# Hybrid stack of SSM, attention, FFN and gated-MLP layers, streamed weights

A Trainium2 kernel in raw Bass, and a series of changes to it. Each change is traced through the code, then its result is given.

SP streams weight units of 1024 words per partition into a ring of four `raw` slots. ScalarE copies each unit into `whi`, GpSimd subtracts to obtain the remainder in `wlo`, and TensorE forms the high and low products of `mm3` in PSUM. ScalarE and VectorE evacuate PSUM and do the convolution, SSM, attention, gating, normalisation and residual steps, with `xres` holding the running residual. Everything is ordered by explicit counting semaphores: `raw_in`, `w_hi`, `w_lo` and `unit_done` for the ring, and one counter or more for each stage, such as `dts`, `gt_sq`, `sq_done` and `res_add`.

## The inputs

The reference program's inputs, by name, type and shape:

~~~text
x: float32 [1, 512, 1024]
sc_ssm_w_in: float32 [1, 1024, 5648]
sc_conv_w: float32 [1, 3, 1024]
ssm_conv_w: float32 [1, 4, 1536]
ssm_conv_b: float32 [1, 1536]
ssm_dt_bias: float32 [1, 16]
ssm_a_log: float32 [1, 16]
ssm_d: float32 [1, 16]
ssm_norm_g: float32 [1, 1024]
sc_ssm_w_out: float32 [1, 2048, 1024]
fox_w_in: float32 [1, 1024, 3088]
fox_b_f: float32 [1, 16]
fox_w_out: float32 [1, 1024, 1024]
ffn_w_up: float32 [2, 1024, 5632]
ffn_conv_w: float32 [2, 3, 5632]
ffn_conv_b: float32 [2, 5632]
ffn_w_down: float32 [2, 2816, 1024]
ln_mix_g: float32 [2, 1024]
ln_mix_b: float32 [2, 1024]
ln_ffn_g: float32 [2, 1024]
ln_ffn_b: float32 [2, 1024]
c_2: float32 [1, 1024]
ada_w_2: float32 [2, 1024, 6144]
ada_b_2: float32 [2, 6144]
norm1_g_2: float32 [2, 1024]
norm2_g_2: float32 [2, 1024]
attn_w_qkv_2: float32 [1, 1024, 1536]
attn_q_norm_g_2: float32 [1, 64]
attn_k_norm_g_2: float32 [1, 64]
attn_w_o_2: float32 [1, 1024, 1024]
gmlp_w_in_2: float32 [1, 1024, 6144]
gmlp_b_in_2: float32 [1, 6144]
gmlp_ln_g_2: float32 [1, 3072]
gmlp_ln_b_2: float32 [1, 3072]
gmlp_w_s_2: float32 [1, 16, 128, 128]
gmlp_b_s_2: float32 [1, 16, 128]
gmlp_w_out_2: float32 [1, 3072, 1024]
mlp_w_in_2: float32 [2, 1024, 4096]
mlp_w_out_2: float32 [2, 4096, 1024]
~~~

## The kernel

This version passes the check below. Parts that the changes do not touch are left out, as marked.

~~~python
from contextlib import ExitStack
import numpy as np
import concourse.bass as bass
from concourse import mybir
F32 = mybir.dt.float32
F32R = mybir.dt.float32r
ALU = mybir.AluOpType
ACT = mybir.ActivationFunctionType
AX = mybir.AxisListType
P = 128
T = 512
NT = T // P
D = 1024
KD = D // P
HALF = 512
UNIT = 1024
RING = 4
D_FF = 2816
NFF = D_FF // P
HEADS = 16
HD = 64
SSM_XBC = 1536
GM_HALF = 3072
NGM = GM_HALF // P
GM_GROUPS = 16
GM_GW = GM_HALF // GM_GROUPS
MLP = 4096
NMLP = MLP // P
ALPHA = 4 ** 0.25
LN_EPS = 1e-5
EPS = 1e-6
KB = 256
LEAD = 3
SC_B, SC_C, SC_H, ZCOL = 0, D, 2 * D, 3 * D
XBC_COL = 4 * D
DT_COL = 4 * D + SSM_XBC
UNITS = [("xbc", 12), ("scp", 16), ("scb", 8), ("z", 8), ("out0", 16), ("up0", 44), ("dn0", 22),
# ... lines 38 to 44 left out
TOTAL_UNITS = _n
NUNITS = dict(UNITS)
END = {k: U0[k] + NUNITS[k] for k in U0}
JIT = [("out0", 8), ("dn0", 11), ("fo", 4), ("dn1", 11), ("o", 4), ("md0", 16), ("go", 12), ("md1", 16)]
PAIRS = dict(JIT)
# ... lines 50 to 74 left out
def build(nc, a, out):
    with ExitStack() as ctx:
        build_in(ctx, nc, a, out)
def build_in(ctx, nc, a, out):
    def sb(name, shape, dt=F32):
        return ctx.enter_context(nc.sbuf_tensor(name, shape, dt))
    base = (nc.sbuf_base + 31) // 32 * 32
    slab_words = (nc.sbuf_usable_end - base) // 4 // 8 * 8
    ctx.enter_context(nc.sbuf_tensor("slab", [P, slab_words], F32))
    cursor = [base]
    def at(name, shape, offset, dt=F32):
        return nc.alloc_sbuf_tensor_at(name, shape, dt, offset=offset)
    def take(name, shape, dt=F32):
        words = int(np.prod(shape[1:]))
        t = at(name, shape, cursor[0], dt)
        cursor[0] += (4 * words + 31) // 32 * 32
        assert cursor[0] <= base + 4 * slab_words, (name, cursor[0] - base - 4 * slab_words)
        return t
# ... lines 93 to 103 left out
    ARENA = 86 * KB
    take("arena", [P, ARENA])
    def arena(name, shape, kb):
        assert kb * KB + int(np.prod(shape[1:])) <= ARENA, name
        return at(name, shape, arena_at + 1024 * kb)
    def scratch(name, shape, kb):
        assert kb * KB + int(np.prod(shape[1:])) <= 32 * KB, name
        return at(name, shape, xt_at + 1024 * kb)
    def actmem(name, shape, kb):
        assert kb * KB + int(np.prod(shape[1:])) <= 16 * KB, name
        return at(name, shape, act_at + 1024 * kb)
    consts = take("consts", [P, 4, P])
    ident, tri, ones, cmask = (consts[:, i] for i in range(4))
    NTAB = 6
# ... lines 118 to 132 left out
    ps = ctx.enter_context(nc.psum_tensor("ps", [P, 8, 512], F32))
# ... lines 134 to 163 left out
    ADA_N = 6 * D // 4
# ... lines 165 to 197 left out
    def sem(name):
        return ctx.enter_context(nc.semaphore(name))
# ... lines 200 to 214 left out
    sc_h, sc_step, scb_done, z_done = sem("sc_h"), sem("sc_step"), sem("scb_done"), sem("z_done")
    dts, dta = sem("dt_dve"), sem("dt_act")
    tok_tp, tok_ev_a, tok_ev_d = sem("tok_tp"), sem("tok_ev_act"), sem("tok_ev_dve")
    cums_mm, ssd_g, ssd_r, ssd_d, ssd_e, ssd_cbm, ssd_m, ssd_x, ssd_mm, ssd_y, ssd_prev = (
        sem(n) for n in ("cums_mm", "ssd_g", "ssd_r", "ssd_d", "ssd_e", "ssd_cbm", "ssd_m", "ssd_x", "ssd_mm",
                         "ssd_y", "ssd_prev"))
    gt_u, gt_sq, gt_std, gt_r, gt_n, gt_tp, gt_ev = (
        sem(n) for n in ("gate_u", "gate_sq", "gate_std", "gate_r", "gate_n", "gate_tp", "gate_ev"))
    ff_act, ff_dve = sem("ff_act"), sem("ff_dve")
# ... lines 224 to 240 left out
    def rows(ap):
        return ap.rearrange("(c p) -> c p", p=P)
    blocks = [[("scw", a["sc_conv_w"][0].rearrange("k (c p) -> (k c) p", p=P), 24),
               ("ssmw", a["ssm_conv_w"][0].rearrange("k (c p) -> (k c) p", p=P), 48),
# ... lines 245 to 247 left out
    for i in range(2):
# ... lines 249 to 253 left out
        blocks.append([(f"cw{i}_2u", cw[2, 0], 22), (f"cw{i}_2g", cw[2, 1], 22), (f"cb{i}u", cb[0], 22),
                       (f"cb{i}g", cb[1], 22), (f"lnf{i}g", rows(a["ln_ffn_g"][i]), 8),
                       (f"lnf{i}b", rows(a["ln_ffn_b"][i]), 8),
                       [("gbin", rows(a["gmlp_b_in_2"][0, 0:GM_HALF]), 24),
                        ("glng", rows(a["gmlp_ln_g_2"][0]), 24)][i]])
    blocks.append([("adab", a["ada_b_2"].rearrange("l (c p) -> (l c) p", p=P), 96),
# ... lines 260 to 269 left out
    def col(name, i=0):
        if isinstance(i, int):
            return tab[:, TAB[name] + i:TAB[name] + i + 1]
        return tab[:, bass.ds(i + TAB[name], 1)]
    def kview(w):
        return w.rearrange("(c p) n -> p c n", p=P)
    w_in0, w_out0 = kview(a["sc_ssm_w_in"][0]), kview(a["sc_ssm_w_out"][0])
    w_fox, w_fo = kview(a["fox_w_in"][0]), kview(a["fox_w_out"][0])
    w_up = [kview(a["ffn_w_up"][i]) for i in range(2)]
    w_dn = [kview(a["ffn_w_down"][i]) for i in range(2)]
    w_qkv, w_o = kview(a["attn_w_qkv_2"][0]), kview(a["attn_w_o_2"][0])
    w_gin, w_gout = kview(a["gmlp_w_in_2"][0]), kview(a["gmlp_w_out_2"][0])
    w_mi = [kview(a["mlp_w_in_2"][i]) for i in range(2)]
    w_mo = [kview(a["mlp_w_out_2"][i]) for i in range(2)]
    w_ada = [a["ada_w_2"][i].rearrange("(k p) (m n) -> p k m n", p=P, m=4) for i in range(2)]
    def run(eng, n, body):
        q, r = divmod(n, RING)
        if q > 1:
            with eng.Fori(0, q) as i:
                for j in range(RING):
                    body(i * RING + j, j)
        else:
            for j in range(q * RING):
                body(j, j)
        for j in range(r):
            body(q * RING + j, j)
    def wait_raw(eng, start, e, j):
        s = (start + j) % RING
        if isinstance(e, int):
            eng.wait_ge(raw_in[s], 16 * ((start + e) // RING + 1))
        else:
            eng.wait_ge(raw_in[s], (e - j) * 4 + 16 * ((start + j) // RING + 1))
    def sp_value(sp, x):
        if isinstance(x, int):
            return x
        v = sp.snap(x)
        sp.lower_val(v * 4)
        return v
    def f_src(sp, w, c0, e):
        return w[:, :, bass.ds(sp_value(sp, e * P + c0), P)]
    def f_dst(s):
        return raw[:, s].rearrange("p (k n) -> p k n", k=KD)
    def t_dst(s):
        return raw[:, s].rearrange("p (k n) -> p k n", k=2)
    def t_src(sp, w, pair, c0):
        return w[:, bass.ds(sp_value(sp, pair * 2), 2), c0:c0 + HALF]
    def sp_load(sp, start, e, j, src, dst):
        u = start + e
        s = (start + j) % RING
        if not isinstance(u, int):
            sp.wait_ge(w_lo, e + (start - RING + 1))
        elif u >= RING:
            sp.wait_ge(w_lo, u - RING + 1)
        sp.dma_start(dst, src).then_inc(raw_in[s], 16)
    def sp_f(sp, name, w, c0, n=None, off=0):
        start, n = U0[name] + off, n or NUNITS[name]
        if start == 0:
            for e in range(RING):
                sp_load(sp, 0, e, e, f_src(sp, w, c0, e), f_dst(e))
            start, n, c0 = RING, n - RING, c0 + RING * P
        run(sp, n, lambda e, j: sp_load(sp, start, e, j, f_src(sp, w, c0, e), f_dst((start + j) % RING)))
    def sp_pairs(sp, name, w, c_even, c_odd, n):
        start = U0[name]
        def body(i):
            for j in range(RING):
                c0 = (c_even, c_odd)[j % 2] + (j // 2) * P
                s = (start + j) % RING
                at_col = sp_value(sp, i * (2 * P) + c0)
                sp.wait_ge(w_lo, i * RING + (start + j - RING + 1))
                sp.dma_start(f_dst(s), w[:, :, bass.ds(at_col, P)]).then_inc(raw_in[s], 16)
        with sp.Fori(0, n // RING) as i:
            body(i)
    def sp_t(sp, name, w, pairs, cols):
        for h, c0 in enumerate(cols):
            start = U0[name] + h * pairs
            run(sp, pairs, lambda e, j: sp_load(sp, start, e, j, t_src(sp, w, e, c0), t_dst((start + j) % RING)))
    block = ctx.enter_context(nc.Block())
    @block.sync
    def _(sp):
        sp_f(sp, "xbc", w_in0, XBC_COL)
        sp_pairs(sp, "scp", w_in0, SC_C, SC_H, 16)
        sp_f(sp, "scb", w_in0, SC_B)
        sp_t(sp, "z", w_in0, 4, [ZCOL, ZCOL + HALF])
        sp_t(sp, "out0", w_out0, 8, [0, HALF])
        sp_pairs(sp, "up0", w_up[0], D_FF, 0, 44)
        sp_t(sp, "dn0", w_dn[0], 11, [0, HALF])
        sp_f(sp, "fqk", w_fox, 0)
        sp_t(sp, "fv", w_fox, 4, [2 * D, 2 * D + HALF])
        sp_t(sp, "fo", w_fo, 4, [0, HALF])
        sp_pairs(sp, "up1", w_up[1], D_FF, 0, 44)
        sp_t(sp, "dn1", w_dn[1], 11, [0, HALF])
        sp_t(sp, "qkv", w_qkv, 4, [D, 0, HALF])
        sp_t(sp, "o", w_o, 4, [0, HALF])
        sp_f(sp, "mu0", w_mi[0], 0)
        sp_t(sp, "md0", w_mo[0], 16, [0, HALF])
        sp_f(sp, "gu", w_gin, 0)
        start = U0["gv"]
        with sp.Fori(0, 6) as h:
            for j in range(4):
                s = (start + j) % RING
                at_col = sp_value(sp, h * HALF + GM_HALF)
                sp.wait_ge(w_lo, h * 4 + (start + j - RING + 1))
                sp.dma_start(t_dst(s), w_gin[:, 2 * j:2 * j + 2, bass.ds(at_col, HALF)]).then_inc(raw_in[s], 16)
        sp_t(sp, "go", w_gout, 12, [0, HALF])
        sp_f(sp, "mu1", w_mi[1], 0)
        sp_t(sp, "md1", w_mo[1], 16, [0, HALF])
        sp.wait_ge(res_add, 64)
        sp.dma_start(out[0].rearrange("(t p) d -> p t d", p=P), xres[:]).then_inc(out_in, 16)
        sp.wait_ge(out_in, 16)
    @block.gpsimd
    def _(pool):
        with pool.Fori(0, TOTAL_UNITS // RING) as i:
            for j in range(RING):
                pool.wait_ge(w_hi, i * RING + (j + 1))
                pool.tensor_tensor(wlo[:, j], raw[:, j], whi[:, j].bitcast(F32), ALU.subtract).then_inc(w_lo, 1)
    LAST = TOTAL_UNITS
    def act_whi(act, start, e, j):
        u, s = start + e, (start + j) % RING
        if isinstance(u, int) and u >= LAST:
            return
        wait_raw(act, start, e, j)
        if not isinstance(u, int):
            act.wait_ge(unit_done, e + (start - RING + 1))
        elif u >= RING:
            act.wait_ge(unit_done, u - RING + 1)
        act.activation(whi[:, s], raw[:, s], ACT.Copy).then_inc(w_hi, 1)
    AHEAD = 3
    def bank_f(j):
        return 4 + j % 4
    def act_params(act):
        n = [0]
        def load(dst, src, s):
            act.dma_start(dst, src).then_inc(s, 16)
            n[0] += 16
# ... lines 404 to 412 left out
    TAB_LOADS = 16 * len(loads)
    def act_table(act):
        act.wait_ge(tab_tp, 1)
        act.activation(tab[:, 0:4 * P], ps[:, 0, :], ACT.Copy).then_inc(tab_ready, 1)
        act.wait_ge(tab_tp, 2)
        act.activation(tab[:, 4 * P:6 * P], ps[:, 1, 0:2 * P], ACT.Copy).then_inc(tab_ready, 1)
        act.wait_ge(tab_ready, 2)
        act.activation(ccol[:], tab[:, TAB["c"]:TAB["c"] + KD], ACT.Silu).then_inc(prep, 1)
        act.wait_ge(small_in, 16 * 5)
        act.activation(wf_hi_t[:], wf_raw[:], ACT.Copy).then_inc(wf_hi, 1)
    def act_xt(act, q, scale, bias):
        for k in range(KD):
            act.wait_ge(xt_tp, KD * q + k + 1)
            if k >= 2:
                act.wait_ge(xt_lo, KD * q + k - 1)
            if scale is None:
                act.activation(xf[:, k % 2], ps[:, k % 4], ACT.Copy).then_inc(xt_ev, 1)
            else:
                act.activation(xf[:, k % 2], ps[:, k % 4], ACT.Identity, scale=scale(k), bias=bias(k)).then_inc(xt_ev, 1)
    def act_xbc(act):
        S = U0["xbc"]
        def unit(e, j):
            b = j % 2
            act_whi(act, S + AHEAD, e, j)
            act.wait_ge(unit_done, e + (S + 1))
            act.activation(cv0[:, b], ps[:, bank_f(j)], ACT.Identity, scale=col("ssmw", e + 36 if isinstance(e, int) else e + 36),
                           bias=col("ssmb", e)).then_inc(xbc_aff, 1)
            act.wait_ge(xbc_conv, e * 3 + 3)
            dst = xbcT[:, e:e + 1] if isinstance(e, int) else xbcT[:, bass.ds(e, 1)]
            act.activation(dst, cv0[:, b:b + 1], ACT.Silu).then_inc(xbc_silu, 1)
        run(act, 12, unit)
    def act_soft(act, s_dve, s_act):
        act.wait_ge(s_dve, 3)
        act.activation(sm[:, 3], sm[:, 2], ACT.Exp, scale=-1.0).then_inc(s_act, 1)
        act.wait_ge(s_dve, 4)
        act.activation(sm[:, 7], sm[:, 4], ACT.Ln).then_inc(s_act, 1)
    def act_scp(act):
        S = U0["scp"]
        with act.Fori(0, 4) as i:
            for j in range(RING):
                act_whi(act, S + AHEAD, i * RING + j, j)
                if j % 2:
                    act.wait_ge(unit_done, i * RING + (S + j + 1))
                    act.wait_ge(sc_step, i * 8 + (4 * (j // 2) + 1))
                    act.activation(hb[:, j // 2], ps[:, bank_f(j)], ACT.Copy).then_inc(sc_h, 1)
    def act_plain(act, name):
        S, n = U0[name], NUNITS[name]
        run(act, n, lambda e, j: act_whi(act, S + AHEAD, e, j))
    def act_z(act):
        S = U0["z"]
        for e in range(9):
            if e < 8:
                act_whi(act, S + AHEAD, e, e % 4)
            if e and e % 4 == 0:
                h = e // 4 - 1
                act.wait_ge(unit_done, S + 4 * h + 4)
                for t in range(NT):
                    act.activation(zs[:, t, h * HALF:(h + 1) * HALF], ps[:, 4 * h + t], ACT.Silu).then_inc(z_done, 1)
    def act_ssd(act):
        for g in range(0, 12, 2):
            t, r = divmod(g, 3)
            act.wait_ge(tok_tp, g + 1)
            if r < 2:
                act.activation(xs_tok[:, t, r * HALF:(r + 1) * HALF], ps[:, g % 4], ACT.Copy).then_inc(tok_ev_a, 1)
            else:
                act.activation(b_tok[:, t], ps[:, g % 4, 0:256], ACT.Copy).then_inc(tok_ev_a, 1)
        act.wait_ge(dts, 15)
        act.activation(sm[:, 12], sm[:, 15], ACT.Exp).then_inc(dta, 1)
        act.activation(sm[:, 13], sm[:, 11], ACT.Exp).then_inc(dta, 1)
        act.activation(sm[:, 14], ps[:, 1, 64:128].rearrange("p (c h) -> p c h", c=NT), ACT.Exp).then_inc(dta, 1)
        for c in range(NT):
            act.wait_ge(ssd_d, 2 * c + 2)
            act.activation(mbuf[:], mbuf[:], ACT.Exp).then_inc(ssd_e, 1)
        for t in range(NT):
            act.wait_ge(gt_u, t + 1)
            for g in range(2):
                if t or g:
                    act.wait_ge(gt_sq, 2 * t + g)
                act.activation(ssd_sq[:], y_tok[:, t, g * HALF:(g + 1) * HALF], ACT.Square,
                               accum_out=sumsq[:, t, g:g + 1]).then_inc(gt_sq, 1)
        act.wait_ge(gt_sq, 8)
        act.activation(mv[:], sumsq[:], ACT.Sqrt, scale=1.0 / HALF, bias=eps_ln[:, 0:1]).then_inc(gt_std, 1)
        for k in range(KD):
            act.wait_ge(gt_tp, k + 1)
            act.activation(ya_yb[:, 8 + k], ps[:, k % 4], ACT.Copy, scale=col("normg", k)).then_inc(gt_ev, 1)
    def act_jit(act, name, src, after_h0=None, last=False):
        H, S, A = PAIRS[name], U0[name], A0[name]
        def split(m0, e, j, k0):
            k = k0 + e
            x = src[:, 2 * k:2 * k + 2] if isinstance(k, int) else src[:, bass.ds(e * 2 + 2 * k0, 2)]
            act.activation(ahi[:, (m0 + j) % 2], x, ACT.Copy).then_inc(a_hi, 1)
        def step(m0, k0, e, j, whi_too=True):
            if whi_too:
                act_whi(act, S + m0 + 1, e, j)
            act.wait_ge(unit_done, e + (S + m0 - 1))
            split(m0, e, j, k0)
        split(0, 0, 0, 0)
        split(1, 0, 0, 1)
        run(act, H - 2, lambda e, j: step(2, 2, e, j))
        for e in range(3):
            step(H + e, e, 0, 0)
# ... lines 514 to 516 left out
        if n:
            run(act, n, lambda e, j: step(H + 3, 3, e, j))
        if last:
            step(2 * H - 1, H - 1, 0, 0, whi_too=False)
        else:
            act_whi(act, S + 2 * H + 1, 0, 0)
            act_whi(act, S + 2 * H + 2, 0, 0)
    def act_ln(act, q, name, g_ap, b_ap):
        act.wait_ge(unit_done, END[name])
        act.dma_start(gb[:, 0], g_ap.to_broadcast([P, D])).then_inc(gb_in, 16)
        act.dma_start(gb[:, 1], b_ap.to_broadcast([P, D])).then_inc(gb_in, 16)
        act.wait_ge(aggr_done, NT * (q + 1))
        act.activation(std[:], mv[:, :, 1], ACT.Sqrt, bias=eps_ln[:, 0:1]).then_inc(std_done, 1)
    def act_ffn(act, L):
        S, FA, FD = U0[f"up{L}"], 66 * L, 110 * L
        for lo, hi, ada in ((0, 8, True), (8, 11, False)):
            with act.Fori(lo, hi) as i:
                for b in range(2):
# ... lines 535 to 539 left out
                    if ada:
                        for s in range(2):
                            act.wait_ge(ada_acc, i * 4 + (36 * L + 2 * b + s + 3))
                            act.dma_start(adaraw[s][:], w_ada[L][:, bass.ds(i, 1), 2 * b + s]).then_inc(ada_in[s], 16)
                    act.wait_ge(ff_dve, i * 10 + (FD + 5 * b + 2))
                    act.activation(gs[:, b], gt[:, b], ACT.Silu).then_inc(ff_act, 1)
# ... lines 546 to 549 left out
    def act_fox_qk(act):
        S = U0["fqk"]
        for k0, dst, scale in ((0, qh, HD ** -0.5), (8, kh, 1.0)):
            def unit(e, j):
                act_whi(act, S + k0 + AHEAD, e, j)
                act.wait_ge(unit_done, e + (S + k0 + 1))
                for b in range(2):
                    r = slice(64 * b, 64 * b + 64)
                    d = dst[r, 2 * e + b:2 * e + b + 1] if isinstance(e, int) else dst[r, bass.ds(e * 2 + b, 1)]
                    act.activation(d, ps[r, bank_f(j):bank_f(j) + 1], ACT.Copy, scale=scale).then_inc(fqk_ev, 1)
            run(act, 8, unit)
    def act_attn(act, A, ptb, causal):
        B = 64 * A
        for n in range(64 + LEAD):
            if n < 64:
                N = (n % 4 + 1) * P if causal else T
                act.wait_ge(at_max, B + n + 1)
                if n >= 3:
                    act.wait_ge(at_tp, B + n - 2)
                act.activation(pbuf[:, n % 3, 0:N], ps[:, n % 3, 0:N], ACT.Exp, bias=rowst[:, 0, n:n + 1],
                               accum_out=rowst[:, 1, n:n + 1]).then_inc(at_exp, 1)
            m = n - LEAD
            if m >= 0:
                h, i = divmod(m, 4)
                c = i + 1 if causal else NT
                act.wait_ge(at_tp, B + m + 1)
                if i == 0 and h >= 2:
                    act.wait_ge(at_pv, 16 * A + h - 1)
                act.activation(ptb[:, h % 2, 0:c, i * P:(i + 1) * P],
                               ps[:, 3 + m % 2, 0:c * P].rearrange("p (c q) -> p c q", c=c), ACT.Copy).then_inc(at_pt, 1)
    def act_square(act, s, h, tiles_ready):
        for t in range(NT):
            tiles_ready(t)
            if t:
                act.wait_ge(sq_done, 8 * s + 4 * h + t)
            act.activation(junk[:, h * HALF:(h + 1) * HALF], xres[:, t, h * HALF:(h + 1) * HALF], ACT.Square,
                           accum_out=sumsq[:, t, h:h + 1]).then_inc(sq_done, 1)
    def act_rms(act, s):
        act.wait_ge(aggr_done, 16 + s + 1)
        act.activation(std[:], mv[:, :, 0], ACT.Sqrt, scale=1.0 / D, bias=eps_ln[:, 1:2]).then_inc(std_done, 1)
    def act_qkv(act):
        S = U0["qkv"]
        act.dma_start(cs[:], a["cs"].rearrange("(t p) a d -> p t a d", p=P)).then_inc(qkg_in, 16)
        act.dma_start(qkg[:, 0], a["attn_q_norm_g_2"].to_broadcast([P, HD])).then_inc(qkg_in, 16)
        act.dma_start(qkg[:, 1], a["attn_k_norm_g_2"].to_broadcast([P, HD])).then_inc(qkg_in, 16)
        for e in range(13):
            if e < 12:
                act_whi(act, S + AHEAD, e, e % 4)
            if e and e % 4 == 0:
                hh = e // 4 - 1
                nh = 4 if hh == 0 else 8
                act.wait_ge(unit_done, S + 4 * hh + 4)
                if hh:
# ... lines 603 to 621 left out
    def act_gate(act, s):
        act.wait_ge(gate_mm, s + 1)
        act.activation(gate[:], ps[:, 4:6], ACT.Copy).then_inc(gate_ev, 1)
    def act_mlp(act, L):
        S = U0[f"mu{L}"]
        def unit(e, j):
            act_whi(act, S + AHEAD, e, j)
            act.wait_ge(unit_done, e + (S + 1))
            v = e + (32 * L - 1)
            if not isinstance(v, int) or v > 0:
                act.wait_ge(mlp_done, v)
            act.activation(relu[:, j % 2], ps[:, bank_f(j)], ACT.Relu).then_inc(relu_done, 1)
# ... lines 634 to 638 left out
    def act_gu(act):
        S = U0["gu"]
        def unit(e, j):
            act_whi(act, S + AHEAD, e, j)
            act.wait_ge(unit_done, e + (S + 1))
            d = uT[:, e:e + 1] if isinstance(e, int) else uT[:, bass.ds(e, 1)]
            act.activation(d, ps[:, bank_f(j):bank_f(j) + 1], ACT.Gelu, bias=col("gbin", e)).then_inc(gu_ev, 1)
        run(act, 24, unit)
    def act_gv(act):
        S = U0["gv"]
        def load_bias(hh):
            if hh >= 2:
                act.wait_ge(gv_add, 4 * (hh - 1))
            c0 = GM_HALF + hh * HALF
            act.dma_start(bb[:, hh % 2], a["gmlp_b_in_2"][:, c0:c0 + HALF].to_broadcast([P, HALF])
                          ).then_inc(bb_in[hh % 2], 16)
        load_bias(0)
# ... lines 656 to 671 left out
        act.wait_ge(gv_aggr, 4)
        act.activation(std[:], mv[:, :, 1], ACT.Sqrt, bias=eps_ln[:, 1:2]).then_inc(gv_std, 1)
        for b in range(4):
            act.wait_ge(ws_tp, b + 1)
# ... lines 676 to 741 left out
            def squares(h, r=r, s=s):
                act_square(act, s + 1, h, lambda t: act.wait_ge(res_add, 8 * r + 4 * h + t + 1))
# ... lines 744 to 750 left out
    def dve_xt(dve, q):
        for k in range(KD):
            dve.wait_ge(xt_ev, KD * q + k + 1)
            dve.tensor_copy(xhi[:, k], xf[:, k % 2]).then_inc(xt_hi, 1)
            dve.wait_ge(xt_hi, KD * q + k + 1)
            dve.tensor_tensor(xlo[:, k], xf[:, k % 2], xhi[:, k].bitcast(F32), ALU.subtract).then_inc(xt_lo, 1)
    def dve_xbc(dve):
        with dve.Fori(0, 3) as i:
# ... lines 759 to 767 left out
    def dve_soft(dve, s_dve, s_act, base_mm, bias, positive, dst):
        n = [0]
        def step(ins):
            ins.then_inc(s_dve, 1)
            n[0] += 1
            dve.wait_ge(s_dve, n[0])
# ... lines 774 to 790 left out
        else:
            step(dve.scalar_tensor_tensor(dst, sm[:, 0], 0.0, sm[:, 7], ALU.min, ALU.subtract))
        return n[0]
    def dve_scp(dve):
        with dve.Fori(0, 4) as i:
            for b in range(2):
                p, y = pb[:, b:b + 1], ya_yb[:, bass.ds(i * 2 + b, 1)]
                s = i * 8 + (4 * b + 1)
                dve.wait_ge(sc_h, i * 2 + (b + 1))
                dve.tensor_tensor(p, ps[:, bank_f(2 * b):bank_f(2 * b) + 1], hb[:, b:b + 1], ALU.mult).then_inc(sc_step, 1)
                dve.wait_ge(sc_step, s + 1)
                dve.tensor_scalar(y, p, col("scw", i * 2 + (16 + b)), None, ALU.mult).then_inc(sc_step, 1)
                for k in range(2):
                    d = k + 1
                    dve.wait_ge(sc_step, s + 2 + k)
                    yd = ya_yb[:, bass.ds(i * 2 + b, 1), d:]
                    dve.scalar_tensor_tensor(yd, pb[:, b:b + 1, :T - d], col("scw", i * 2 + (8 * (1 - k) + b)), yd,
                                             ALU.mult, ALU.add).then_inc(sc_step, 1)
    def dve_scb(dve):
        S = U0["scb"]
        dve.wait_ge(sc_step, 33)
        def unit(e, j):
            dve.wait_ge(unit_done, e + (S + 1))
            y = ya_yb[:, bass.ds(e, 1)]
            dve.tensor_tensor(y, ps[:, bank_f(j):bank_f(j) + 1], y, ALU.mult).then_inc(scb_done, 1)
        run(dve, 8, unit)
    def bc_h(x):
        return x.unsqueeze(2).to_broadcast([P, 16, HD])
    def heads(x):
        return x.rearrange("p (h d) -> p h d", d=HD)
    def dve_ssd(dve):
        for g in range(1, 12, 2):
            t, r = divmod(g, 3)
            dve.wait_ge(tok_tp, g + 1)
            if r < 2:
                dve.tensor_copy(xs_tok[:, t, r * HALF:(r + 1) * HALF], ps[:, g % 4]).then_inc(tok_ev_d, 1)
            else:
                dve.tensor_copy(b_tok[:, t], ps[:, g % 4, 0:256]).then_inc(tok_ev_d, 1)
        dve.wait_ge(cums_mm, 1)
        dve.tensor_copy(sm[:, 11], ps[:, 1, 0:64].rearrange("p (c h) -> p c h", c=NT)).then_inc(dts, 1)
        dve.wait_ge(dts, 14)
        dve.tensor_tensor(sm[:, 15], ps[:, 1, 64:128].rearrange("p (c h) -> p c h", c=NT), sm[:, 11], ALU.subtract
                          ).then_inc(dts, 1)
        ny, nprev = 0, 0
        for c in range(NT):
            dt_c, adt_c, acs_c = sm[:, 9, c], sm[:, 10, c], sm[:, 11, c]
            if c:
                dve.wait_ge(ssd_y, ny)
            dve.tensor_tensor(gbuf[:], tri.unsqueeze(1).to_broadcast([P, 16, P]),
                              adt_c.unsqueeze(2).to_broadcast([P, 16, P]), ALU.mult).then_inc(ssd_g, 1)
            if c == 0:
                dve.wait_ge(tok_ev_a, 6)
                dve.wait_ge(tok_ev_d, 6)
            dve.tensor_tensor(heads(xdt[:]), heads(xs_tok[:, c]), bc_h(dt_c), ALU.mult).then_inc(ssd_x, 1)
            if c == 0:
                dve.wait_ge(dta, 6)
            dve.wait_ge(ssd_x, 2 * c + 1)
            dve.tensor_tensor(heads(xdd[:]), heads(xdt[:]), bc_h(sm[:, 12, c]), ALU.mult).then_inc(ssd_x, 1)
            dve.wait_ge(ssd_r, c + 1)
            dve.tensor_tensor(mbuf[:], ps[:, 4:8].rearrange("p b (h t) -> p (b h) t", t=P),
                              acs_c.unsqueeze(2).to_broadcast([P, 16, P]), ALU.subtract).then_inc(ssd_d, 1)
            dve.wait_ge(ssd_d, 2 * c + 1)
            dve.tensor_scalar(mbuf[:], mbuf[:], 0.0, None, ALU.min).then_inc(ssd_d, 1)
# ... lines 854 to 863 left out
            def ystep(ins):
                nonlocal ny
                ins.then_inc(ssd_y, 1)
                ny += 1
# ... lines 868 to 894 left out
        dve.wait_ge(gt_std, 1)
        dve.reciprocal(mv[:], mv[:]).then_inc(gt_r, 1)
        dve.wait_ge(gt_r, 1)
        for t in range(NT):
            for g in range(2):
                y = y_tok[:, t, g * HALF:(g + 1) * HALF]
                dve.tensor_scalar(y, y, mv[:, t, g:g + 1], None, ALU.mult).then_inc(gt_n, 1)
    def dve_jit(dve, name, src, after_h0):
        H, A = PAIRS[name], A0[name]
        def step(m0, k0, e, j):
            dve.wait_ge(a_hi, e + (A + m0 + 1))
            x = src[:, 2 * (k0 + e):2 * (k0 + e) + 2] if isinstance(e, int) else src[:, bass.ds(e * 2 + 2 * k0, 2)]
            s = (m0 + j) % 2
            dve.tensor_tensor(alo[:, s], x, ahi[:, s].bitcast(F32), ALU.subtract).then_inc(a_lo, 1)
        run(dve, H, lambda e, j: step(0, 0, e, j))
        for e in range(2):
            step(H, 0, e, e)
        after_h0()
        run(dve, H - 2, lambda e, j: step(H + 2, 2, e, j))
    def dve_ln_half(dve, r, name, h):
        dve.wait_ge(unit_done, U0[name] + (h + 1) * PAIRS[name])
        if h == 0 and r:
            dve.wait_ge(res_done, 4 * r)
        for t in range(NT):
            x = xres[:, t, h * HALF:(h + 1) * HALF]
            n = 8 * r + 4 * h + t + 1
            dve.scalar_tensor_tensor(x, x, ALPHA, ps[:, 4 * h + t], ALU.mult, ALU.add).then_inc(res_add, 1)
            dve.wait_ge(res_add, n)
            dve.bn_stats(stats[:, t, h], x).then_inc(stat_done, 1)
    def dve_ln_end(dve, r):
        dve.wait_ge(stat_done, 8 * r + 8)
        for t in range(NT):
            dve.bn_aggr(mv[:, t], stats[:, t, 0:2].rearrange("p a b -> p (a b)")).then_inc(aggr_done, 1)
        dve.wait_ge(std_done, r + 1)
        dve.reciprocal(rstd[:], std[:]).then_inc(rstd_done, 1)
        dve.wait_ge(rstd_done, r + 1)
        for t in range(NT):
            dve.tensor_scalar(nrm[:, t], xres[:, t], mv[:, t, 0:1], rstd[:, t:t + 1], ALU.subtract, ALU.mult
                              ).then_inc(nrm_done, 1)
    def dve_resid(dve, r):
        dve.wait_ge(gb_in, 32 * (r + 1))
        dve.wait_ge(nrm_done, 4 * r + 4)
        for t in range(NT):
            dve.tensor_tensor(xres[:, t], nrm[:, t], gb[:, 0], ALU.mult).then_inc(res_mul, 1)
        for t in range(NT):
            dve.wait_ge(res_mul, 4 * r + t + 1)
            dve.tensor_tensor(xres[:, t], xres[:, t], gb[:, 1], ALU.add).then_inc(res_done, 1)
    def dve_ffn(dve, L):
        FA, FD = 66 * L, 110 * L
# ... lines 944 to 969 left out
    def dve_mod(dve, L):
        dve.wait_ge(mod_mm, L + 1)
        dve.tensor_tensor(modc[:, L], ps[:, 7, 0:48], tab[:, TAB["adab"] + 48 * L:TAB["adab"] + 48 * L + 48], ALU.add
                          ).then_inc(mod_done, 1)
# ... lines 974 to 984 left out
            def rows16(x, r0):
                return x[r0:r0 + 16, par::2]
# ... lines 987 to 992 left out
    AUG = 16
    def dve_fv(dve):
        S = U0["fv"]
        for h in range(2):
            dve.wait_ge(unit_done, S + 4 * h + 4)
            for t in range(NT):
                dve.tensor_copy(vtok[:, t, h * HALF:(h + 1) * HALF], ps[:, 4 * h + t]).then_inc(fv_ev, 1)
    def dve_attn(dve, A, oT, causal):
        B = 64 * A
        def pv_out(pr):
            dve.wait_ge(at_pv, 16 * A + 2 * pr + 2)
            dve.tensor_copy(oT[:, pr], ps[:, 5 + pr % 2]).then_inc(at_o, 1)
        for n in range(65):
            if n < 64:
                N = (n % 4 + 1) * P if causal else T
# ... lines 1008 to 1010 left out
            if m >= 0:
                N = (m % 4 + 1) * P if causal else T
# ... lines 1013 to 1020 left out
    def dve_rms_end(dve, s):
        dve.wait_ge(sq_done, 8 * (s + 1))
        dve.tensor_tensor(mv[:, :, 0], sumsq[:, :, 0], sumsq[:, :, 1], ALU.add).then_inc(aggr_done, 1)
        dve.wait_ge(std_done, 4 + s + 1)
        dve.reciprocal(rstd[:], std[:]).then_inc(rstd_done, 1)
        dve.wait_ge(rstd_done, 4 + s + 1)
        for t in range(NT):
            dve.tensor_scalar(nrm[:, t], xres[:, t], rstd[:, t:t + 1], None, ALU.mult).then_inc(nrm_done, 1)
    def dve_gated_half(dve, s, name, h):
        r = 4 + s
        dve.wait_ge(unit_done, U0[name] + (h + 1) * PAIRS[name])
        dve.wait_ge(gate_ev, s + 1)
        for t in range(NT):
            c = slice(h * HALF, (h + 1) * HALF)
            dve.tensor_tensor(nrm[:, t, c], ps[:, 4 * h + t], gate[:, c], ALU.mult).then_inc(gated, 1)
            dve.wait_ge(gated, 8 * s + 4 * h + t + 1)
            dve.tensor_tensor(xres[:, t, c], xres[:, t, c], nrm[:, t, c], ALU.add).then_inc(res_add, 1)
    def dve_qkv(dve):
        S = U0["qkv"]
        n = 0
        for hh in range(3):
# ... lines 1042 to 1052 left out
            for t in range(NT):
# ... lines 1054 to 1058 left out
                def step(ins):
                    nonlocal n
                    ins.then_inc(q_step, 1)
                    n += 1
# ... lines 1063 to 1068 left out
                for e in range(2):
                    step(dve.tensor_tensor(pair(rb)[:, :, :, e], pair(qn)[:, :, :, 1 - e],
                                           tabs[:, :, e].unsqueeze(1).to_broadcast([P, nh, HD // 2]), ALU.mult))
                dve.wait_ge(q_step, n)
                step(dve.tensor_tensor(dst, ra[:, 0:w], rb[:, 0:w], ALU.add))
        assert n == 72
    def dve_gate(dve, s):
        g0 = 24 * (s % 2) + 16
        for k in range(KD):
            dve.tensor_scalar(gdiag[:, k], ident, modc[:, s // 2, g0 + k:g0 + k + 1], None, ALU.mult).then_inc(gdiag_done, 1)
    def dve_mlp(dve, L):
        def unit(e, j):
            dve.wait_ge(relu_done, e + (32 * L + 1))
            dve.scalar_tensor_tensor(hid_mlp[:, bass.ds(e, 1)], ps[:, bank_f(j):bank_f(j) + 1], 0.0,
                                     relu[:, j % 2:j % 2 + 1], ALU.max, ALU.mult).then_inc(mlp_done, 1)
        run(dve, 32, unit)
    def dve_gv(dve):
        S = U0["gv"]
        for hh in range(6):
            c = slice(hh * HALF, (hh + 1) * HALF)
            dve.wait_ge(unit_done, S + 4 * hh + 4)
            dve.wait_ge(bb_in[hh % 2], 16 * (hh // 2 + 1))
# ... lines 1091 to 1096 left out
        for t in range(NT):
            dve.bn_aggr(mv[:, t], stats[:, t].rearrange("p a b -> p (a b)")).then_inc(gv_aggr, 1)
        dve.wait_ge(gv_std, 1)
        dve.reciprocal(rstd[:], std[:]).then_inc(gv_rstd, 1)
        dve.wait_ge(gv_rstd, 1)
        for t in range(NT):
            dve.tensor_scalar(vt[t][:], vt[t][:], mv[:, t, 0:1], rstd[:, t:t + 1], ALU.subtract, ALU.mult
                              ).then_inc(gv_nrm, 1)
        dve.wait_ge(rs_ev, 4)
# ... lines 1106 to 1120 left out
    def gm_pieces(cc):
        out, c = [], cc * P
        while c < (cc + 1) * P:
            g = c // GM_GW
            e = min((g + 1) * GM_GW, (cc + 1) * P)
            out.append((c - cc * P, e - cc * P, g))
            c = e
        return out
    @block.vector
    def _(dve):
        dve.memset(tabraw[:], 0.0).then_inc(tab_zero, 1)
        dve.memset(eps_ln[:, 0:1], LN_EPS).then_inc(prep, 1)
        dve.memset(eps_ln[:, 1:2], EPS).then_inc(prep, 1)
        dve_xt(dve, 0)
        dve.wait_ge(wf_hi, 1)
        dve.tensor_tensor(wf_lo_t[:], wf_raw[:], wf_hi_t[:].bitcast(F32), ALU.subtract).then_inc(wf_lo, 1)
        dve.wait_ge(tab_ready, 2)
        dve_xbc(dve)
        assert dve_soft(dve, dts, dta, 1, small[:, 0], True, sm[:, 9]) == 12
        dve.wait_ge(dta, 3)
        dve.scalar_tensor_tensor(sm[:, 10], sm[:, 9], -1.0, sm[:, 8, 0].unsqueeze(1).to_broadcast([P, NT, 16]),
                                 ALU.mult, ALU.mult).then_inc(dts, 1)
        dve.wait_ge(dts, 13)
        dve.memset(mv[:], 0.0).then_inc(sc_step, 1)
        dve_scp(dve)
        dve_scb(dve)
        dve_ssd(dve)
        dve_jit(dve, "out0", ya_yb, lambda: dve_ln_half(dve, 0, "out0", 0))
        dve_ln_half(dve, 0, "out0", 1)
        dve_ln_end(dve, 0)
        dve_xt(dve, 1)
        dve_resid(dve, 0)
        dve_ffn(dve, 0)
        def ffn_mid(L, r):
            dve_mod(dve, L)
            dve_ln_half(dve, r, f"dn{L}", 0)
        dve.wait_ge(ff_dve, 110)
        dve_jit(dve, "dn0", hid_ff, lambda: ffn_mid(0, 1))
        dve_ln_half(dve, 1, "dn0", 1)
        dve_ln_end(dve, 1)
        dve_xt(dve, 2)
        dve.wait_ge(wf_hi, 2)
        dve.tensor_tensor(wf_lo_t[:], wf_raw[:], wf_hi_t[:].bitcast(F32), ALU.subtract).then_inc(wf_lo, 1)
        assert dve_soft(dve, fl_dve, fl_act, 2, small[:, 3], False, sm[:, 9]) == 12
        dve_resid(dve, 1)
        dve_fox_aug(dve)
# ... lines 1167 to 1187 left out
        dve_qkv(dve)
        dve_attn(dve, 1, oT2, False)
        for s, (name, src) in enumerate((("o", oT2), ("md0", hid_mlp), ("go", uT), ("md1", hid_mlp))):
            if name == "md0":
# ... lines 1192 to 1205 left out
    def mm3(pe, out, lh, ll, rh, rl, start, stop):
        pe.matmul(out, lh, rh, start=start, stop=False)
        pe.matmul(out, lh, rl, start=False, stop=False)
        return pe.matmul(out, ll, rh, start=False, stop=stop)
    def pe_xt(pe, q):
        if q == 0:
# ... lines 1212 to 1263 left out
    def pe_t_x(pe, name, halves, free):
        S = U0[name]
        for h in range(halves):
            for s, v in free(h):
                pe.wait_ge(s, v)
            for j in range(4):
                pe_t_unit(pe, S + 4 * h, j, j, 4 * (h % 2), xhi[:, 2 * j:2 * j + 2], xlo[:, 2 * j:2 * j + 2], j == 0)
    def pe_t_jit(pe, name, free, mid=None):
        H, S, A = PAIRS[name], U0[name], A0[name]
# ... lines 1273 to 1277 left out
            def unit(m0, e, j, first):
                pe.wait_ge(a_lo, e + (A + m0 + 1))
                s = (m0 + j) % 2
                pe_t_unit(pe, S + m0, e, j, 4 * h, ahi[:, s], alo[:, s], first)
            unit(h * H, 0, 0, True)
            run(pe, H - 1, lambda e, j: unit(h * H + 1, e, j, False))
    def pe_small(pe, q):
        pe.wait_ge(wf_lo, q + 1)
        for t in range(NT):
            for k in range(KD):
                c = slice(t * P, (t + 1) * P)
                ins = mm3(pe, ps[:, 0, t * 16:(t + 1) * 16], xhi[:, k, c], xlo[:, k, c], wf_hi_t[:, k], wf_lo_t[:, k],
                          k == 0, k == KD - 1)
        ins.then_inc(f_mm, 1)
    def pe_ssd(pe):
        pe.wait_ge(xbc_silu, 12)
        pe.wait_ge(z_done, 4)
        for g in range(12):
# ... lines 1296 to 1300 left out
            ins.then_inc(tok_tp, 1)
        pe.wait_ge(dts, 13)
        pe.wait_ge(tok_ev_d, 6)
        adt = sm[:, 10].rearrange("p c h -> p (c h)")
# ... lines 1305 to 1343 left out
    def pe_cum(pe):
        pe.wait_ge(fl_dve, 12)
        for t in range(NT):
            for i in range(t + 1):
                ins = pe.matmul(ps[0:16, 1, t * P:(t + 1) * P], sm[:, 9, i], tri if i == t else ones,
                                start=i == 0, stop=i == t)
        ins.then_inc(cum_mm, 1)
    def pe_attn(pe, A, ptb, causal, q_of, k_of, v_of):
        B = 64 * A
        def weigh(h):
            bank, r = 5 + (h // 2) % 2, 64 * (h % 2)
            pe.wait_ge(at_pt, B + 4 * h + 4)
            if h % 2 == 0 and h >= 4:
                pe.wait_ge(at_o, 8 * A + h // 2 - 1)
            for c in range(NT):
                q0 = c * P if causal else 0
                ins = pe.matmul(ps[r:r + 64, bank, q0:T], v_of(h, c), ptb[:, h % 2, c, q0:T], start=c == 0, stop=c == NT - 1)
            ins.then_inc(at_pv, 1)
        for n in range(64 + LEAD):
            if n < 64:
                h, i = divmod(n, 4)
                N = (i + 1) * P if causal else T
# ... lines 1366 to 1383 left out
    def pe_mod(pe, L):
        pe.wait_ge(ada_acc, 36 * (L + 1))
        for m in range(48):
            ins = pe.matmul(ps[:, 7, m:m + 1], acc[:, m], ones[:, 0:1], start=True, stop=True)
        ins.then_inc(mod_mm, 1)
    def pe_gate(pe, s):
        pe.wait_ge(gdiag_done, KD * (s + 1))
        for k in range(KD):
            ins = pe.matmul(ps[:, 4 + k // 4, (k % 4) * P:(k % 4 + 1) * P], ones, gdiag[:, k], start=True, stop=True)
        ins.then_inc(gate_mm, 1)
    def pe_gv(pe):
        S = U0["gv"]
        def half(h, b, e0):
            for j in range(4):
                pe_t_unit(pe, S, e0 + j, j, 4 * b, xhi[:, 2 * j:2 * j + 2], xlo[:, 2 * j:2 * j + 2], j == 0)
# ... lines 1399 to 1478 left out
        def kb(h):
            return slice(64 * (h // 4 % 2), 64 * (h // 4 % 2) + 64)
# ... lines 1481 to 1503 left out
def kernel(**inputs):
# ... lines 1505 to 1509 left out
    for name, x in list(inputs.items()) + [("consts", consts), ("cs", cs), ("onehot", onehot)]:
        x = np.ascontiguousarray(x)
        arrays[f"in_{name}"] = x
        aps[name] = nc.dram_tensor(f"in_{name}", x.shape, mybir.dt.from_np(x.dtype), kind="ExternalInput").ap()
    out = nc.dram_tensor("out", (1, T, D), F32, kind="ExternalOutput").ap()
# ... lines 1515 to 1518 left out
~~~

## The check

Each version is built for the chip and then run in the instruction-level simulator with its race detector on. The run must end, and the outputs must be finite and agree with the reference within bounds. A version can fail by a data race (a PSUM bank conflict among them), a semaphore race, a deadlock, NaN or inf, wrong values, a read of memory that it has not written, or a refusal by the build. The simulator fills memory that was never written with NaN and refuses most reads of bytes that still belong to an earlier tile.

## Change 1, to the kernel above

~~~diff
--- before.py
+++ after.py
@@ -299,20 +299,16 @@
             eng.wait_ge(raw_in[s], 16 * ((start + e) // RING + 1))
         else:
             eng.wait_ge(raw_in[s], (e - j) * 4 + 16 * ((start + j) // RING + 1))
-    def sp_value(sp, x):
-        if isinstance(x, int):
-            return x
-        v = sp.snap(x)
-        sp.lower_val(v * 4)
-        return v
-    def f_src(sp, w, c0, e):
-        return w[:, :, bass.ds(sp_value(sp, e * P + c0), P)]
+    def f_src(w, c0, e):
+        return w[:, :, bass.ds(e * P + c0, P)] if not isinstance(e, int) else w[:, :, c0 + e * P:c0 + e * P + P]
     def f_dst(s):
         return raw[:, s].rearrange("p (k n) -> p k n", k=KD)
     def t_dst(s):
         return raw[:, s].rearrange("p (k n) -> p k n", k=2)
-    def t_src(sp, w, pair, c0):
-        return w[:, bass.ds(sp_value(sp, pair * 2), 2), c0:c0 + HALF]
+    def t_src(w, pair, c0):
+        k = slice(2 * pair, 2 * pair + 2) if isinstance(pair, int) else bass.ds(pair * 2, 2)
+        c = slice(c0, c0 + HALF) if isinstance(c0, int) else bass.ds(c0, HALF)
+        return w[:, k, c]
     def sp_load(sp, start, e, j, src, dst):
         u = start + e
         s = (start + j) % RING
@@ -325,24 +321,23 @@
         start, n = U0[name] + off, n or NUNITS[name]
         if start == 0:
             for e in range(RING):
-                sp_load(sp, 0, e, e, f_src(sp, w, c0, e), f_dst(e))
+                sp_load(sp, 0, e, e, f_src(w, c0, e), f_dst(e))
             start, n, c0 = RING, n - RING, c0 + RING * P
-        run(sp, n, lambda e, j: sp_load(sp, start, e, j, f_src(sp, w, c0, e), f_dst((start + j) % RING)))
+        run(sp, n, lambda e, j: sp_load(sp, start, e, j, f_src(w, c0, e), f_dst((start + j) % RING)))
     def sp_pairs(sp, name, w, c_even, c_odd, n):
         start = U0[name]
         def body(i):
             for j in range(RING):
                 c0 = (c_even, c_odd)[j % 2] + (j // 2) * P
                 s = (start + j) % RING
-                at_col = sp_value(sp, i * (2 * P) + c0)
                 sp.wait_ge(w_lo, i * RING + (start + j - RING + 1))
-                sp.dma_start(f_dst(s), w[:, :, bass.ds(at_col, P)]).then_inc(raw_in[s], 16)
+                sp.dma_start(f_dst(s), w[:, :, bass.ds(i * (2 * P) + c0, P)]).then_inc(raw_in[s], 16)
         with sp.Fori(0, n // RING) as i:
             body(i)
     def sp_t(sp, name, w, pairs, cols):
         for h, c0 in enumerate(cols):
             start = U0[name] + h * pairs
-            run(sp, pairs, lambda e, j: sp_load(sp, start, e, j, t_src(sp, w, e, c0), t_dst((start + j) % RING)))
+            run(sp, pairs, lambda e, j: sp_load(sp, start, e, j, t_src(w, e, c0), t_dst((start + j) % RING)))
     block = ctx.enter_context(nc.Block())
     @block.sync
     def _(sp):
@@ -367,9 +362,9 @@
         with sp.Fori(0, 6) as h:
             for j in range(4):
                 s = (start + j) % RING
-                at_col = sp_value(sp, h * HALF + GM_HALF)
                 sp.wait_ge(w_lo, h * 4 + (start + j - RING + 1))
-                sp.dma_start(t_dst(s), w_gin[:, 2 * j:2 * j + 2, bass.ds(at_col, HALF)]).then_inc(raw_in[s], 16)
+                sp.dma_start(t_dst(s), w_gin[:, 2 * j:2 * j + 2, bass.ds(h * HALF + GM_HALF, HALF)]
+                             ).then_inc(raw_in[s], 16)
         sp_t(sp, "go", w_gout, 12, [0, HALF])
         sp_f(sp, "mu1", w_mi[1], 0)
         sp_t(sp, "md1", w_mo[1], 16, [0, HALF])
@@ -476,7 +471,7 @@
                 act.activation(xs_tok[:, t, r * HALF:(r + 1) * HALF], ps[:, g % 4], ACT.Copy).then_inc(tok_ev_a, 1)
             else:
                 act.activation(b_tok[:, t], ps[:, g % 4, 0:256], ACT.Copy).then_inc(tok_ev_a, 1)
-        act.wait_ge(dts, 15)
+        act.wait_ge(dts, 14)
         act.activation(sm[:, 12], sm[:, 15], ACT.Exp).then_inc(dta, 1)
         act.activation(sm[:, 13], sm[:, 11], ACT.Exp).then_inc(dta, 1)
         act.activation(sm[:, 14], ps[:, 1, 64:128].rearrange("p (c h) -> p c h", c=NT), ACT.Exp).then_inc(dta, 1)
@@ -486,8 +481,6 @@
         for t in range(NT):
             act.wait_ge(gt_u, t + 1)
             for g in range(2):
-                if t or g:
-                    act.wait_ge(gt_sq, 2 * t + g)
                 act.activation(ssd_sq[:], y_tok[:, t, g * HALF:(g + 1) * HALF], ACT.Square,
                                accum_out=sumsq[:, t, g:g + 1]).then_inc(gt_sq, 1)
         act.wait_ge(gt_sq, 8)
@@ -1141,7 +1134,7 @@
         dve.scalar_tensor_tensor(sm[:, 10], sm[:, 9], -1.0, sm[:, 8, 0].unsqueeze(1).to_broadcast([P, NT, 16]),
                                  ALU.mult, ALU.mult).then_inc(dts, 1)
         dve.wait_ge(dts, 13)
-        dve.memset(mv[:], 0.0).then_inc(sc_step, 1)
+        dve.engine_nop().then_inc(sc_step, 1) if False else dve.memset(mv[:], 0.0).then_inc(sc_step, 1)
         dve_scp(dve)
         dve_scb(dve)
         dve_ssd(dve)
~~~

The change passes DMA offsets as plain expressions instead of through `sp_value`, lowers the `dts` wait in `act_ssd` from 15 to 14, drops its `gt_sq` wait between Squares, and wraps a memset in a constant conditional. Two things are to be checked: whether `sm[:, 15]` is fully written before `act_ssd` reads it, and whether successive Square writes to `ssd_sq` are ordered as the race detector requires.

`dve_soft` raises `dts` 12 times, as its assert states. The `scalar_tensor_tensor` into `sm[:, 10]` makes 13, the `tensor_copy` into `sm[:, 11]` makes 14, and the `tensor_tensor` into `sm[:, 15]` makes 15. VectorE issues that subtraction only after its own `dve.wait_ge(dts, 14)`. In `act_ssd`, `act.wait_ge(dts, 14)` now releases ScalarE on the same count, and the next line is `act.activation(sm[:, 12], sm[:, 15], ACT.Exp)`. A count of 14 proves the copy into `sm[:, 11]` and says nothing of the subtraction. Both engines start from it, one to write `sm[:, 15]` and one to read it, and nothing orders the two. This is a data race that a chip would suffer as well.

The Squares hold a second fault. At `t` = 0 the Squares of `g` = 0 and `g` = 1 both write all of `ssd_sq[:]`, and no wait stands between them. That loop comes below the Exp in `act_ssd`, so the unordered read of `sm[:, 15]` is met first.

Verdict: it fails with a data race.

Result: the version failed with a data race.

~~~text
RaceCondition: Single-core race (core 0)
READ(sm_85) without proper synchronization with prior op WRITE(sm_85) which is DVE instruction #118, but this READ is only synchronized with DVE instructions through #117.
Prior Instruction I-5711 : DVE TensorTensor wait:S[dt_dve]>=14 out=[dt.float32@sm_85_set+960:[[1024, 128], [1, 64]]] in=[dt.float32@ps_set+576:[[4096, 128], [1, 64]], dt.float32@sm_85_set+704:[[1024, 128], [1, 64]]] op=AluOpType.subtract  update:S[dt_dve]++1
Current Instruction I-1835 : ACT Activation wait:S[dt_dve]>=14 out=[dt.float32@sm_85_set+768:[[1024, 128], [1, 64]]] in=[dt.float32@sm_85_set+960:[[1024, 128], [1, 64]], 0, 1, 0] func=ActivationFunctionType.Exp  update:S[dt_act]++1
~~~

## Change 2, to the kernel above

~~~diff
--- before.py
+++ after.py
@@ -300,11 +300,7 @@
         else:
             eng.wait_ge(raw_in[s], (e - j) * 4 + 16 * ((start + j) // RING + 1))
     def sp_value(sp, x):
-        if isinstance(x, int):
-            return x
-        v = sp.snap(x)
-        sp.lower_val(v * 4)
-        return v
+        return x if isinstance(x, int) else sp.snap(x)
     def f_src(sp, w, c0, e):
         return w[:, :, bass.ds(sp_value(sp, e * P + c0), P)]
     def f_dst(s):
@@ -580,8 +576,6 @@
     def act_square(act, s, h, tiles_ready):
         for t in range(NT):
             tiles_ready(t)
-            if t:
-                act.wait_ge(sq_done, 8 * s + 4 * h + t)
             act.activation(junk[:, h * HALF:(h + 1) * HALF], xres[:, t, h * HALF:(h + 1) * HALF], ACT.Square,
                            accum_out=sumsq[:, t, h:h + 1]).then_inc(sq_done, 1)
     def act_rms(act, s):
@@ -1141,7 +1135,7 @@
         dve.scalar_tensor_tensor(sm[:, 10], sm[:, 9], -1.0, sm[:, 8, 0].unsqueeze(1).to_broadcast([P, NT, 16]),
                                  ALU.mult, ALU.mult).then_inc(dts, 1)
         dve.wait_ge(dts, 13)
-        dve.memset(mv[:], 0.0).then_inc(sc_step, 1)
+        dve.engine_nop().then_inc(sc_step, 1) if False else dve.memset(mv[:], 0.0).then_inc(sc_step, 1)
         dve_scp(dve)
         dve_scb(dve)
         dve_ssd(dve)
~~~

The change reduces `sp_value` to a bare `snap` without `lower_val`, removes the `sq_done` wait between Squares in `act_square`, and wraps the `mv` memset in a constant conditional. Two things are to be checked: whether successive Square writes to the same half of `junk` are ordered as the race detector requires, and whether every offset from `sp_value` still lowers to a correct DMA address within SP's registers.

For one `h`, the four Squares of `act_square` all write `junk[:, h * HALF:(h + 1) * HALF]`, the same 512 columns. Between them now stands only `tiles_ready(t)`. The printed caller makes that `act.wait_ge(res_add, 8 * r + 4 * h + t + 1)`, and VectorE raises `res_add` when a tile of `xres` is added. Such a wait proves that tile `t` can be read; it carries no news of the Square of tile `t - 1`, whose signal is `sq_done`. The Trainium skill's page "ScalarE: Activation LUTs" states that back-to-back ACTIVATEs overlap, so issue order does not stand for completion. The Square of `t` = 1 therefore writes `junk` unordered after that of `t` = 0. Each Square has its own `sumsq` column, so a chip's sums would be unharmed; the detector's rule is what breaks.

`sp_value` still returns `sp.snap(x)` of the same expression into the same `bass.ds`, and the function discarded what `sp.lower_val(v * 4)` gave. The columns stay the same, and the `if False` always takes the memset.

Verdict: it fails with a data race.

Result: the version failed with a data race.

~~~text
RaceCondition: Single-core race (core 0)
WRITE(junk_97) without proper synchronization with prior op WRITE(junk_97) which is Activation instruction #820, but this WRITE is only synchronized with Activation instructions through #819.
Prior Instruction I-3623 : ACT Activation wait:S[res_done]>=13 out=[dt.float32@junk_97_set:[[1024, 128], [1, 512]], dt.float32@sumsq_69_set:[[8, 128], [1, 1]]] in=[dt.float32@xres_56_set:[[4096, 128], [1, 512]], 0, 1, 0] func=ActivationFunctionType.Square  update:S[sq_done]++1
Current Instruction I-3625 : ACT Activation wait:S[res_done]>=14 out=[dt.float32@junk_97_set:[[1024, 128], [1, 512]], dt.float32@sumsq_69_set+2:[[8, 128], [1, 1]]] in=[dt.float32@xres_56_set+1024:[[4096, 128], [1, 512]], 0, 1, 0] func=ActivationFunctionType.Square  update:S[sq_done]++1
~~~

## Change 3, to the kernel above

~~~diff
--- before.py
+++ after.py
@@ -334,9 +334,8 @@
             for j in range(RING):
                 c0 = (c_even, c_odd)[j % 2] + (j // 2) * P
                 s = (start + j) % RING
-                at_col = sp_value(sp, i * (2 * P) + c0)
                 sp.wait_ge(w_lo, i * RING + (start + j - RING + 1))
-                sp.dma_start(f_dst(s), w[:, :, bass.ds(at_col, P)]).then_inc(raw_in[s], 16)
+                sp.dma_start(f_dst(s), w[:, :, bass.ds(i * (2 * P) + c0, P)]).then_inc(raw_in[s], 16)
         with sp.Fori(0, n // RING) as i:
             body(i)
     def sp_t(sp, name, w, pairs, cols):
~~~

The change removes the `sp_value` call from `sp_pairs` and puts the column expression directly into the `bass.ds` of the weight load. Two things are to be checked: whether `i * (2 * P) + c0` lowers at each DMA to the right column within the registers SP has, and whether the `w_lo` wait still precedes each DMA that refills its `raw` slot.

`i` is the value of `with sp.Fori(0, n // RING) as i`. The wait in the same body already computes with it, and `act.dma_start(adaraw[s][:], w_ada[L][:, bass.ds(i, 1), 2 * b + s])` puts a loop value straight into a DMA's `bass.ds`. The expression is the one that `sp_value` snapped. For "scp" there are 4 trips, and the last `j` = 3 load covers columns 2944 to 3071, just below `ZCOL`. For the up weights there are 11 trips, and the highest load starts at 2816 + 128 + 2560 = 5504 and ends at 5632, twice `D_FF`. The removed line formed the column ahead of the wait and kept it; now each column is formed at its DMA from `i`, so no snapped column is held across the wait.

`sp.wait_ge(w_lo, i * RING + (start + j - RING + 1))` still stands directly before the DMA. For unit u it demands u - 3 subtractions, the last being that of unit u - 4, the slot's previous tenant. GpSimd raises `w_lo` after waiting on `w_hi`, so both readers of `raw` have finished before the refill.

Verdict: it passes the check.

Result: the version passed the check.

## Change 4, to the kernel above

~~~diff
--- before.py
+++ after.py
@@ -580,8 +580,6 @@
     def act_square(act, s, h, tiles_ready):
         for t in range(NT):
             tiles_ready(t)
-            if t:
-                act.wait_ge(sq_done, 8 * s + 4 * h + t)
             act.activation(junk[:, h * HALF:(h + 1) * HALF], xres[:, t, h * HALF:(h + 1) * HALF], ACT.Square,
                            accum_out=sumsq[:, t, h:h + 1]).then_inc(sq_done, 1)
     def act_rms(act, s):
~~~

The change removes from `act_square` the `sq_done` wait that stood before every Square but the first of each half. Two things are to be checked: whether successive Square writes to the same half of `junk` are ordered as the race detector requires, and whether the `sq_done` wait in `dve_rms_end` still covers all eight `sumsq` columns before they are added.

`act_square` runs `t` = 0 to 3 for a fixed `h`, and every Square has `junk[:, h * HALF:(h + 1) * HALF]` as its output, 512 columns that do not depend on `t`. What remains ahead of each is `tiles_ready(t)`. In the printed caller this waits on `res_add`, which `dve_gated_half` raises after adding into `xres`; inside that tile loop VectorE waits only on `gated`, its own counter. So `res_add` orders the Square's input and brings no knowledge that the Square of `t - 1` has completed. That completion is told by `sq_done`, and ScalarE no longer waits on it. From `t` = 1 on, each write of `junk` is unordered after the one before, a data race.

`dve.wait_ge(sq_done, 8 * (s + 1))` still covers the sums: each stage has 2 halves of 4 Squares, each adding one, so the count needs all eight. Every Square has its own `sumsq[:, t, h:h + 1]`. A chip's sums would thus be unharmed; the fault is against the detector's rule on `junk`.

Verdict: it fails with a data race.

Result: the version failed with a data race.

~~~text
RaceCondition: Single-core race (core 0)
WRITE(junk_97) without proper synchronization with prior op WRITE(junk_97) which is Activation instruction #820, but this WRITE is only synchronized with Activation instructions through #819.
Prior Instruction I-3741 : ACT Activation wait:S[res_done]>=13 out=[dt.float32@junk_97_set:[[1024, 128], [1, 512]], dt.float32@sumsq_69_set:[[8, 128], [1, 1]]] in=[dt.float32@xres_56_set:[[4096, 128], [1, 512]], 0, 1, 0] func=ActivationFunctionType.Square  update:S[sq_done]++1
Current Instruction I-3743 : ACT Activation wait:S[res_done]>=14 out=[dt.float32@junk_97_set:[[1024, 128], [1, 512]], dt.float32@sumsq_69_set+2:[[8, 128], [1, 1]]] in=[dt.float32@xres_56_set+1024:[[4096, 128], [1, 512]], 0, 1, 0] func=ActivationFunctionType.Square  update:S[sq_done]++1
~~~
